# A change to a kernel

A Trainium2 kernel in Tile. Each change is traced through the code before it is run; then its result is given, and at the end why.

## The inputs

From the reference program:

~~~python
D_MODEL = 1024
BATCH = 1
SEQ = 512
DEPTH = 2
DA_HEADS = 4
DA_QK_DIM = 64
DA_V_DIM = 2 * DA_QK_DIM
DA_ROT_DIM = DA_QK_DIM // 4
ROPE_THETA = 500000.0
Q_BLOCK = 128
RET_HEADS = 4
RET_QK_DIM = 32
RET_V_DIM = 2 * RET_QK_DIM
RET_THETA = 10000.0
RET_CHUNK = 128
POOL_GROUPS = 4
POOL_DIM = 64
POOL_WINDOWS = (2, 4, 8, 16)
DA_WIDTH = DA_HEADS * DA_V_DIM
RET_WIDTH = RET_HEADS * RET_V_DIM
POOL_WIDTH = POOL_GROUPS * POOL_DIM
MIX_WIDTH = DA_WIDTH + RET_WIDTH + POOL_WIDTH
SPLIT_SIZES = (DA_HEADS * 2 * DA_QK_DIM, DA_HEADS * 2 * DA_QK_DIM, DA_WIDTH,
               RET_HEADS * RET_QK_DIM, RET_HEADS * RET_QK_DIM, RET_WIDTH, RET_WIDTH,
               POOL_WIDTH)
IN_WIDTH = 2560
D_FF = 2816
CONV_WIDTH = 3
EPS = 1e-6
kernel_name = "hymba_style_diffattn_retention_pool_hybrid"
_drawn_inputs = setup_inputs
def setup_inputs(seed: int = 0) -> dict:
    key = jax.random.key(seed)
    ks = jax.random.split(key, 24)
    f32 = jnp.float32
    def nrm(k, shape, scale):
        return jax.random.normal(k, shape, f32) * scale
    def gain(k, shape):
        return 1.0 + 0.05 * jax.random.normal(k, shape, f32)
    L = DEPTH
    return {
        "x": nrm(ks[0], (BATCH, SEQ, D_MODEL), 1.0),
        "norm_mix_pre": gain(ks[1], (L, D_MODEL)),
        "norm_mix_post": gain(ks[2], (L, D_MODEL)),
        "w_in": nrm(ks[3], (L, D_MODEL, IN_WIDTH), D_MODEL ** -0.5),
        "lambda_q1": nrm(ks[4], (L, DA_QK_DIM), 0.1),
        "lambda_k1": nrm(ks[5], (L, DA_QK_DIM), 0.1),
        "lambda_q2": nrm(ks[6], (L, DA_QK_DIM), 0.1),
        "lambda_k2": nrm(ks[7], (L, DA_QK_DIM), 0.1),
        "diff_subln": gain(ks[8], (L, DA_V_DIM)),
        "ret_norm": gain(ks[9], (L, RET_WIDTH)),
        "pool_w": nrm(ks[10], (L, POOL_GROUPS, POOL_DIM, POOL_DIM), POOL_DIM ** -0.5),
        "pool_scale": 0.5 + 0.1 * jax.random.normal(ks[11], (L, POOL_WIDTH), f32),
        "w_out": nrm(ks[12], (L, MIX_WIDTH, D_MODEL), MIX_WIDTH ** -0.5),
        "norm_mlp_pre": gain(ks[13], (L, D_MODEL)),
        "norm_mlp_post": gain(ks[14], (L, D_MODEL)),
        "w_up": nrm(ks[15], (L, D_MODEL, 2 * D_FF), D_MODEL ** -0.5),
        "conv_w": nrm(ks[16], (L, CONV_WIDTH, 2 * D_FF), CONV_WIDTH ** -0.5),
        "conv_b": nrm(ks[17], (L, 2 * D_FF), 0.02),
        "w_down": nrm(ks[18], (L, D_FF, D_MODEL), D_FF ** -0.5),
    }
def setup_inputs(seed=0):
    import zlib
    import numpy as np
    out = dict(_drawn_inputs(seed))
    spreads = {}
    factors = {}
    for name, (base, spread) in spreads.items():
        noise = np.random.default_rng([zlib.crc32(name.encode()), seed]).standard_normal(out[name].shape)
        drawn = base * np.exp(spread * noise) if base else spread * noise
        out[name] = __import__('jax').numpy.asarray(drawn.astype(out[name].dtype))
    for name, factor in factors.items():
        out[name] = (out[name] * factor).astype(out[name].dtype)
    return out
~~~

## The kernel

This version passes the check below. Parts that the changes do not touch are left out, as marked.

~~~python
# ... lines 1 to 6 stand in the diff
from concourse import mybir
from concourse._compat import with_exitstack
F32 = mybir.dt.float32
F32R = mybir.dt.float32r
I32 = mybir.dt.int32
AF = mybir.ActivationFunctionType
# ... lines 13 to 18 stand in the diff
DEPTH = 2
NT = S // P
KC = D // P
DFF = 2816
# ... lines 23 to 28 left out
NW = 6
NRAW = 3
_CONST_PARTS = [
    ("ident", 128), ("mask", 128), ("decay", 512), ("xi", 128), ("zeta", 4), ("bm", 4),
# ... lines 33 to 40 left out
_PAR_PARTS = [("conv", 44 * 4), ("gmix", 8), ("gmlp", 8), ("subln", 1), ("retn", 2), ("pools", 2), ("pw", 256)]
_PAR_AT = {}
# ... lines 43 to 47 left out
def _constants():
# ... lines 49 to 65 left out
    pos = np.arange(S, dtype=np.float32)
    for name, rot, theta in (("a", 16, 500000.0), ("r", 32, 10000.0)):
# ... lines 68 to 70 left out
        for f, fn in (("cos", np.cos), ("sin", np.sin)):
            t = fn(ang).reshape(NT, P, half).transpose(1, 0, 2)
# ... lines 73 to 80 left out
def tile_trunk(ctx: ExitStack, tc: tile.TileContext, x, win, wout, wup, wdown, gpost, par, lam, const, out):
    nc = tc.nc
    te, ve, se, ge, sy = nc.tensor, nc.vector, nc.scalar, nc.gpsimd, nc.sync
    one = ctx.enter_context(tc.tile_pool(name="one", bufs=1))
    wp = ctx.enter_context(tc.tile_pool(name="wp", bufs=NW))
    rp = ctx.enter_context(tc.tile_pool(name="rp", bufs=NRAW))
    t4p = ctx.enter_context(tc.tile_pool(name="t4p", bufs=2))
# ... lines 88 to 94 stand in the diff
        return f"{s}_{uid[0]}"
    TAGS = {"m": ["m"] * 4, "x": ["s", "s", "b", "o"]}
    BUFS = {"m": 4, "s": 2, "b": 1, "o": 1}
    def bank(tag, shape=(P, 512)):
        return pp.tile(list(shape), F32, tag=tag, name=nm("ps_" + tag), bufs=BUFS[tag])
    ROLES = {"any": list(range(8)), "p0": [0, 1, 2], "p1": [3, 4], "aT": [5, 6], "on": [7]}
    turn = {r: 0 for r in ROLES}
    def t2(role="any", w=512):
        ring = ROLES[role]
        k = ring[turn[role] % len(ring)]
        turn[role] += 1
        return t2p.tile([P, w], F32, tag=f"t2_{k}", name=nm("t2"), padded_shape=[P, 512])
    def t4():
        return t4p.tile([P, D], F32, tag="t4", name=nm("t4"))
    def small(w):
        return sp.tile([P, w], F32, tag="sm", name=nm("sm"), padded_shape=[P, 16])
    def rot_tmp(w):
        return sp.tile([P, w], F32, tag="rt", name=nm("rt"), bufs=2, padded_shape=[P, 256])
    cst = one.tile([P, NCONST], F32, tag="cst", name="cst")
    def C(name):
        lo, hi = _CONST_AT[name]
        return cst[:, lo:hi]
    ident = C("ident")
    xs = one.tile([P, NT, D], F32, tag="xs", name="xs")
    hth = one.tile([P, KC, S], F32R, tag="hth", name="hth")
    htl = one.tile([P, KC, S], F32R, tag="htl", name="htl")
    units = []
    for l in range(DEPTH):
        for s in range(5):
            for j in range(4):
                units.append((win[l, s, j], ("in", l, j)))
# ... lines 126 to 134 left out
    state = {"dma": 0, "split": 0, "free": NW, "space": None}
    params = {}
    def load_params(l):
        t = one.tile([P, NPAR], F32, tag="par", name=nm("par"))
        se.dma_start(t, par[l])
        pr = {k: t[:, lo:hi] for k, (lo, hi) in _PAR_AT.items()}
# ... lines 141 to 149 left out
        ve.tensor_tensor(out=lp.rearrange("p (a d) -> p a d", a=2), in0=lv[:, :, 0, :], in1=lv[:, :, 1, :], op=ALU.mult)
# ... lines 151 to 155 left out
        ve.tensor_tensor(out=nl, in0=le[:, 1:2], in1=le[:, 0:1], op=ALU.subtract)
# ... lines 157 to 164 left out
        r = rp.tile([P, D], F32, tag="raw", name=nm("raw"))
        sy.dma_start(r, units[j][0])
        raws[j] = r
    def emit_split():
        j = state["split"]
# ... lines 170 to 172 left out
        if kind == "out" and i >= KC - 3:
            if state["space"] is None:
                return False
            n = 2 * (i - KC + 3)
            h, lo = state["space"][:, n, :], state["space"][:, n + 1, :]
        else:
            if state["free"] == 0:
                return False
            state["free"] -= 1
            h = wp.tile([P, D], F32R, tag="wh", name=nm("wh"))
            lo = wp.tile([P, D], F32R, tag="wl", name=nm("wl"))
        state["split"] += 1
        r = raws.pop(j)
        if kind == "down":
            se.copy(h, r)
            ve.tensor_tensor(out=lo, in0=r, in1=h.bitcast(F32), op=ALU.subtract)
        else:
            pr = params[l]
            if kind == "out":
                cuts = [(0, D, pr["ws"][:, i:i + 1])]
            else:
                g = pr["gmix" if kind == "in" else "gmlp"]
                cuts = [(c * 512, c * 512 + 512, g[:, 2 * i + c:2 * i + c + 1]) for c in range(2)]
            for a, b, sc in cuts:
                se.activation(h[:, a:b], r[:, a:b], AF.Copy, scale=sc)
# ... lines 198 to 249 stand in the diff
        del halves[j]
        kind, l, i = units[j][1]
        if kind != "out" or i < KC - 3:
            pending.append(2)
    def tick():
        for i in range(len(pending)):
            pending[i] -= 1
        while pending and pending[0] <= 0:
# ... lines 258 to 272 stand in the diff
        ve.tensor_scalar(v, ss, inv_n, EPS, op0=ALU.mult, op1=ALU.add)
        ve.tensor_scalar(hv, ss, 0.5 * inv_n, 0.5 * EPS, op0=ALU.mult, op1=ALU.add)
        ve.tensor_scalar(y.bitcast(I32), v.bitcast(I32), -0.5, RSQRT_MAGIC, op0=ALU.mult, op1=ALU.add)
        for _ in range(3):
            if n == 1:
                ve.tensor_scalar(t, y, y, hv, op0=ALU.mult, op1=ALU.mult)
                ve.tensor_scalar(y, t, 1.5, y, op0=ALU.subtract, op1=ALU.mult)
            else:
                ve.tensor_tensor(out=t, in0=y, in1=y, op=ALU.mult)
                ve.tensor_tensor(out=t, in0=t, in1=hv, op=ALU.mult)
                ve.scalar_tensor_tensor(y, t, 1.5, y, op0=ALU.subtract, op1=ALU.mult)
        return y
    def norm_token(t):
        ss = small(1)
        h = t4()
        se.activation(h, xs[:, t, :], AF.Square, accum_out=ss)
        r = rsqrt(ss, 1, 1.0 / D)
        se.activation(h, xs[:, t, :], AF.Copy, scale=r)
        return h
    def transpose_token(t, h, tags):
        for half in range(2):
            b = bank(tags[half])
            for c in range(4):
                kc = half * 4 + c
                te.transpose(b[:, c * P:(c + 1) * P], h[:, kc * P:(kc + 1) * P], ident)
            bv = b.rearrange("p (c q) -> p c q", c=4)
            dh = hth[:, half * 4:half * 4 + 4, t * P:(t + 1) * P]
            se.copy(dh, bv)
            ve.tensor_tensor(out=htl[:, half * 4:half * 4 + 4, t * P:(t + 1) * P], in0=bv, in1=dh.bitcast(F32), op=ALU.subtract)
    def finish_token(t, ys, gp):
        ss = small(2)
        yg = [t2(), t2()]
        for h in range(2):
            scr = t2()
            se.activation(scr, ys[h], AF.Square, accum_out=ss[:, h:h + 1])
        for h in range(2):
            ve.tensor_tensor(out=yg[h], in0=ys[h], in1=gp[:, h * 512:(h + 1) * 512], op=ALU.mult)
        s1 = small(1)
        ve.tensor_tensor(out=s1, in0=ss[:, 0:1], in1=ss[:, 1:2], op=ALU.add)
        r = rsqrt(s1, 1, 1.0 / D)
        for h in range(2):
            xh = xs[:, t, h * 512:(h + 1) * 512]
            ve.scalar_tensor_tensor(xh, yg[h], r, xh, op0=ALU.mult, op1=ALU.add)
    def load_gain(row):
        g = one.tile([P, D], F32, tag="gain", name=nm("gain"))
# ... lines 318 to 326 stand in the diff
            kc = 2 * j + c
            sl = slice(t * P, (t + 1) * P)
            mm3(ps, hth[:, kc, sl], htl[:, kc, sl], wh[:, c * 512:(c + 1) * 512], wl[:, c * 512:(c + 1) * 512],
                start=(kc == 0), stop=(kc == KC - 1))
    def item_feat(ps, j, ft, u, a=0, b=S):
        wh, wl = halves[u]
        for c in range(2):
            kc = 2 * j + c
            sl = slice(c * 512 + ft * P, c * 512 + (ft + 1) * P)
            mm3(ps[:, a:b], wh[:, sl], wl[:, sl], hth[:, kc, a:b], htl[:, kc, a:b], start=(kc == 0), stop=(kc == KC - 1))
    CHUNKS = {0: (1, range(0, 4)), 1: (2, range(4, 6)), 2: (3, range(6, 7)), 3: (4, range(7, 8))}
    def chunk_tiles(which):
        res = {}
        for w in which:
            tg, ks = CHUNKS[w]
            th = one.tile([P, len(ks), S], F32R, tag=f"ch{tg}", name=nm("ch"))
            tl = one.tile([P, len(ks), S], F32R, tag=f"cl{tg}", name=nm("cl"))
            for c, k in enumerate(ks):
                res[k] = (th, tl, c)
# ... lines 346 to 363 stand in the diff
    emit_dma()
    se.dma_start(cst[:, P:], const[:, P:])
    load_params(0)
    emit_dma()
# ... lines 368 to 383 stand in the diff
    q_order = (0, 1, 2, 3)
    for l in range(DEPTH):
        pr = params[l]
        u0 = unit[0]
        U = one.tile([P, 12 * 512], F32, tag="U", name=nm("U"))
        qT = U[:, 0:2048].rearrange("p (h s) -> p h s", h=4)
        kT = U[:, 2048:4096].rearrange("p (h s) -> p h s", h=4)
        vv = U[:, 4096:6144].rearrange("p (t f) -> p t f", t=4)
        vr = one.tile([P, NT, 256], F32, tag="U4", name=nm("vr"))
        sg = one.tile([P, 2, S], F32, tag="gain", name=nm("sg"))
        rtok = [one.tile([P, 2, 256], F32, tag=f"ch{3 + f}", name=nm("rtok")) for f in range(2)]
        pooled = [one.tile([P, S], F32, tag=f"cl{3 + f}", name=nm("pooled")) for f in range(2)]
        mixc = chunk_tiles([0, 1])
        def rope(src, groups, width, half, cos, sin):
            v = src.rearrange("p (g d) -> p g d", d=width)
            rot = v[:, :, 0:2 * half].rearrange("p g (s e) -> p g s e", s=2)
            n = groups * 2 * half
            shp = [P, groups, 2, half]
            ct, st = rot_tmp(n), rot_tmp(n)
            cv = ct.rearrange("p (g s e) -> p g s e", g=groups, s=2)
            sv = st.rearrange("p (g s e) -> p g s e", g=groups, s=2)
            cb = cos.unsqueeze(1).unsqueeze(1).to_broadcast(shp)
            sb = sin.unsqueeze(1).unsqueeze(1).to_broadcast(shp)
            ve.tensor_tensor(out=cv, in0=rot, in1=cb, op=ALU.mult)
            ve.tensor_tensor(out=sv, in0=rot, in1=sb, op=ALU.mult)
            ve.tensor_tensor(out=v[:, :, 0:half], in0=cv[:, :, 0, :], in1=sv[:, :, 1, :], op=ALU.subtract)
            ve.tensor_tensor(out=v[:, :, half:2 * half], in0=cv[:, :, 1, :], in1=sv[:, :, 0, :], op=ALU.add)
        cosa = C("cosa").rearrange("p (t e) -> p t e", t=NT)
# ... lines 412 to 459 stand in the diff
                          rhs=kT[64 * m:64 * m + 64, h, 0:n], start=True, stop=True)
                ve.tensor_tensor(out=sb[:, n - P:n], in0=sb[:, n - P:n], in1=C("mask"), op=ALU.add)
                ve.tensor_reduce(nm2[:, m:m + 1], sb[:, 0:n], axis=AX.X, op=ALU.max, negate=True)
# ... lines 463 to 470 stand in the diff
            ve.tensor_tensor(out=c2, in0=rc[:, 1:2], in1=pr["nlam"], op=ALU.mult)
# ... lines 472 to 478 stand in the diff
            b = bank("b")
            for k in range(i + 1):
                te.transpose(b[:, k * P:(k + 1) * P], a[:, k * P:(k + 1) * P], ident)
# ... lines 482 to 489 stand in the diff
                o_of[i] = bank("o")
            o = o_of[i]
# ... lines 492 to 498 stand in the diff
                ss = small(4)
                ve.tensor_reduce(ss, sq.rearrange("p (h d) -> p h d", h=4), axis=AX.X, op=ALU.add)
                r = rsqrt(ss, 4, 1.0 / P)
                on = t2("on")
# ... lines 503 to 511 stand in the diff
            dh = th[:, 0:n, i * P:(i + 1) * P]
            se.copy(dh, bv)
            ve.tensor_tensor(out=tl[:, 0:n, i * P:(i + 1) * P], in0=bv, in1=dh.bitcast(F32), op=ALU.subtract)
        def unit_e(i):
# ... lines 516 to 527 stand in the diff
        def ret_1(c):
            tok = rtok[c // 2][:, c % 2, :]
            b = bank("b")
            te.transpose(b[:, 0:P], tok[:, 0:P], ident)
            te.transpose(b[:, P:2 * P], tok[:, P:2 * P], ident)
            w = t4()
            qe, kq, kz = w[:, 0:512], w[:, 512:768], w[:, 768:896]
            ge.memset(qe, 0.0)
            zeta = C("zeta").unsqueeze(2).to_broadcast([P, 4, 32])
            ve.tensor_tensor(out=kz.rearrange("p (h d) -> p h d", h=4), in0=tok[:, 128:256].rearrange("p (h d) -> p h d", h=4), in1=zeta, op=ALU.mult)
            for h in range(4):
                sl = slice(32 * h, 32 * h + 32)
                se.copy(qe[sl, h * P:(h + 1) * P], b[sl, 0:P])
# ... lines 541 to 558 stand in the diff
            if c > 0:
                te.matmul(b[:, 0:256], lhsT=kq[:, P:2 * P], rhs=st_bd[0], start=True, stop=False, skip_group_check=True)
# ... lines 561 to 578 stand in the diff
            ve.tensor_reduce(mu, ob, axis=AX.X, op=ALU.add)
            ve.tensor_scalar(mu, mu, 1.0 / 64, None, op0=ALU.mult)
# ... lines 581 to 588 stand in the diff
            ve.tensor_reduce(ss, sq.rearrange("p (h d) -> p h d", h=4), axis=AX.X, op=ALU.add)
# ... lines 590 to 612 stand in the diff
            def window(dst, src, lag, sl=slice(0, P)):
                ve.tensor_copy(dst[sl, 0:lag], src[sl, 0:lag])
                ve.tensor_tensor(out=dst[sl, lag:S], in0=src[sl, lag:S], in1=src[sl, 0:S - lag], op=ALU.add)
            window(a, u, 1)
            if f == 1:
                window(b2, a, 2)
                window(a, b2, 4)
            window(b2, a, 8 if f else 2, slice(64, 128))
            fx = C("fix").rearrange("p (f e) -> p f e", f=2)
# ... lines 622 to 669 stand in the diff
                banks[s, t] = bank("m")
            u = u0 + 4 * s + j
            (item_feat if s == 4 else item_tok)(banks[s, t], j, t, u)
            if rel:
# ... lines 674 to 688 stand in the diff
                if t not in ys:
# ... lines 690 to 699 stand in the diff
                if hook is not None:
# ... lines 701 to 735 stand in the diff
        conv = pr["conv"].rearrange("p (f c) -> p f c", c=4)
        U2 = one.tile([P, 12, S], F32, tag="U", name=nm("U2"))
        U3 = one.tile([P, 2, S], F32, tag="U4", name=nm("U3"))
        def act32(k):
            return U2[:, k - KC, :] if k < KC + 12 else U3[:, k - KC - 12, :]
        slots = chunk_tiles(range(4))
        gates = {}
        def conv_f(ps, f):
            acc = t2()
            se.activation(acc, ps, AF.Identity, bias=conv[:, f, 3:4], scale=conv[:, f, 2:3])
            ve.scalar_tensor_tensor(acc[:, 1:S], ps[:, 0:S - 1], conv[:, f, 1:2], acc[:, 1:S], op0=ALU.mult, op1=ALU.add)
            ve.scalar_tensor_tensor(acc[:, 2:S], ps[:, 0:S - 2], conv[:, f, 0:1], acc[:, 2:S], op0=ALU.mult, op1=ALU.add)
            return acc
        def up_done(ps, g, ft):
            if ft < 2:
# ... lines 751 to 757 stand in the diff
                gt = gates.pop(k)
                if k < KC:
                    ve.tensor_tensor(out=acc, in0=acc, in1=gt, op=ALU.mult)
                    ah, al, c = slots[k]
                    se.copy(ah[:, c, :], acc)
# ... lines 763 to 769 stand in the diff
            bks = {}
            def up_item(j, ft, a, b, rel, done_):
                if ft not in bks:
                    bks[ft] = bank(tags[ft])
                item_feat(bks[ft], j, ft, u0 + 4 * g + j, a, b)
                if rel:
                    release(u0 + 4 * g + j)
                if done_:
                    up_done(bks[ft], g, ft)
# ... lines 779 to 786 stand in the diff
        split_at = set()
        def prep_act(k):
            if k in slots or k >= NFF:
                return
            dst = (hth, htl, k - KC) if k < 2 * KC else slots[k - 2 * KC]
# ... lines 792 to 798 stand in the diff
                split_at.add(k)
                prep_act(KC + 2 * (k - 2))
                prep_act(KC + 2 * (k - 2) + 1)
        def act_lhs(k, t):
            a, b, c = slots[k]
            return a[:, c, t * P:(t + 1) * P], b[:, c, t * P:(t + 1) * P]
        q_order = (2, 3, 0, 1)
        plan = [(k, t) for pair in ((0, 1), (2, 3)) for k in range(2) for t in pair]
# ... lines 807 to 813 stand in the diff
    import concourse.bacc as _bacc
    import concourse.tile as _tile
    from concourse import mybir as _mybir
    from concourse.bass_utils import run_bass_kernel_spmd as _run
    a = {k: _np.asarray(v) for k, v in inputs.items()}
    L = DEPTH
# ... lines 820 to 822 left out
    pw = _np.zeros((L, P, 256), _np.float32)
    for g in range(4):
        r, f = g % 2, g // 2
        pw[:, 64 * r:64 * r + 64, 128 * f + 64 * r:128 * f + 64 * r + 64] = a["pool_w"][:, g]
    lam = _np.concatenate([a["lambda_q1"], a["lambda_k1"], a["lambda_q2"], a["lambda_k2"]], axis=-1)
    par = _np.concatenate([
        conv, cols(a["norm_mix_pre"]), cols(a["norm_mlp_pre"]), a["diff_subln"][:, :, None],
        cols(a["ret_norm"]), cols(a["pool_scale"]), pw], axis=-1)
    win = a["w_in"].reshape(L, 4, 2, P, 5, 512).transpose(0, 4, 1, 3, 2, 5).reshape(L, 5, 4, P, D)
    wup = a["w_up"].reshape(L, 4, 2, P, 2, NG, 256).transpose(0, 5, 1, 3, 2, 4, 6).reshape(L, NG, 4, P, D)
    gpost = _np.stack([a["norm_mix_post"], a["norm_mlp_post"]], axis=1).reshape(2 * L, D)
    feed = {
        "x": a["x"].reshape(S, D), "win": win, "wout": a["w_out"].reshape(L, KC, P, D), "wup": wup,
        "wdown": a["w_down"].reshape(L, NFF, P, D), "gpost": gpost, "par": par, "lam": lam, "cst": _constants(),
# ... lines 837 to 839 left out
    for name, v in feed.items():
        v = _np.ascontiguousarray(v)
        arrays[f"in_{name}"] = v
        args.append(nc.dram_tensor(f"in_{name}", v.shape, _mybir.dt.from_np(v.dtype), kind="ExternalInput").ap())
    args.append(nc.dram_tensor("out_0", (S, D), _mybir.dt.float32, kind="ExternalOutput").ap())
# ... lines 845 to 848 left out
~~~

## The check

Each version is built for the chip and then run in the instruction-level simulator with its race detector on. The run must end, and the outputs must be finite and agree with the reference within bounds. A version can fail by a data race, a semaphore race, a deadlock, NaN or inf, wrong values, a read of memory that it has not written, or a refusal by the build. The simulator fills memory that was never written with NaN and refuses most reads of bytes that still belong to an earlier tile. Tile gives a tile its slot at its first write; tiles of one tag take their slots in the order in which the code first writes them, while other ready work may be reordered; a deadlock over slots is found when the kernel is built. The race detector takes semaphore waits and drains, with what follows from them, as order. Queue order serves between TensorE's matmuls and transposes, except in the row-tile case below; on another engine it does not order a compute instruction's write after an earlier compute instruction's read, whatever the distance. It also counts as data races, when nothing orders them, two engines on one PSUM bank and 32-partition quadrant, reads included; two matmuls from different row tiles of one tiling mode into one bank and quadrant; and two Pool instructions in which different Q7 cores both read or both write the same 16 partitions, the cores being counted from each operand's start partition. A wait on an engine's compute instruction covers its earlier compute instructions. Most reads of SBUF or PSUM bytes last written under another tensor's name are refused, padding included.

## Change 1, to the kernel above

~~~diff
--- before.py
+++ after.py
@@ -1,6 +1,6 @@
 import math
 from collections import deque
-from contextlib import ExitStack
+from contextlib import ExitStack, contextmanager
 import numpy as np
 import concourse.bass as bass
 import concourse.tile as tile
@@ -13,6 +13,7 @@
 ALU = mybir.AluOpType
 AX = mybir.AxisListType
 PSUM = bass.MemoryType.PSUM
+ORDER = mybir.DependencyInfo(mybir.DependencyClass.NoSync, mybir.DependencyReason.SCHED_ONLY)
 P = 128
 D = 1024
 S = 512
@@ -88,7 +89,6 @@
     t2p = ctx.enter_context(tc.tile_pool(name="t2p", bufs=1))
     sp = ctx.enter_context(tc.tile_pool(name="sp", bufs=12))
     pp = ctx.enter_context(tc.tile_pool(name="pp", bufs=1, space=PSUM))
-    ctx.enter_context(tc.manual_schedule())
     uid = [0]
     def nm(s):
         uid[0] += 1
@@ -198,52 +198,7 @@
                 ve.scalar_tensor_tensor(lo[:, a:b], r[:, a:b], sc, h[:, a:b].bitcast(F32), op0=ALU.mult, op1=ALU.subtract)
         halves[j] = (h, lo)
         emit_dma()
-        chain(clk["p"], A(D), V(D))
         return True
-    clk = {"p": 0.0, "v": 0.0, "s": 0.0}
-    done = {}
-    tasks = []
-    bank_free = {"s": [0.0, 0.0], "b": [0.0], "o": [0.0]}
-    def on_pe(cost, *needs):
-        clk["p"] = max([clk["p"]] + [done[k] for k in needs]) + cost
-        return clk["p"]
-    def chain(t, *ops):
-        for e, c in ops:
-            t = clk[e] = max(clk[e], t + 0.1) + c
-        return t
-    def V(n, small=0):
-        return ("v", 0.2 + n / 960.0 + 0.2 * small)
-    def A(n):
-        return ("s", 0.25 + n / 1400.0)
-    class Task:
-        def __init__(self, key, fn, needs=(), banks=()):
-            self.key, self.fn, self.needs, self.banks = key, fn, list(needs), banks
-        def ready(self):
-            if not all(k in done for k in self.needs):
-                return False
-            t = max([done[k] for k in self.needs] + [sorted(bank_free[b])[n - 1] for b, n in self.banks] + [0.0])
-            return t <= clk["p"]
-        def emit(self):
-            tasks.remove(self)
-            for k in self.needs:
-                force(k)
-            for b, n in self.banks:
-                clk["p"] = max(clk["p"], sorted(bank_free[b])[n - 1])
-            on_pe(0.0, *self.needs)
-            self.fn()
-            assert self.key in done, self.key
-    def frees(b, t):
-        r = bank_free[b]
-        r[r.index(min(r))] = t
-    def force(key):
-        if key not in done:
-            next(t for t in tasks if t.key == key).emit()
-    def side():
-        while True:
-            t = next((t for t in tasks if t.ready()), None)
-            if t is None:
-                return
-            t.emit()
     pending = deque()
     def release(j):
         assert j in halves
@@ -258,15 +213,28 @@
             pending.popleft()
             state["free"] += 1
         emit_split()
-    def main(cost, fn, u, needs=()):
-        side()
-        for k in needs:
-            force(k)
+    STEP = 200
+    clock = [10 * STEP]
+    @contextmanager
+    def at(p):
+        old = tc.cur_priority
+        tc.cur_priority = int(p)
+        yield
+        tc.cur_priority = old
+    line = []
+    def mm(*a, **k):
+        r = te.matmul(*a, **k)
+        if line:
+            tc.add_manual_dep(r.ins, line[-1].ins.name, ORDER, reason="order of main groups")
+        line.append(r)
+        return r
+    def main(fn, u):
         while u not in halves:
             assert emit_split()
-        on_pe(cost, *needs)
-        fn()
-        tick()
+        with at(clock[0]):
+            fn()
+            tick()
+        clock[0] += STEP
     def rsqrt(ss, n, inv_n):
         w = small(4 * n)
         v, hv, y, t = (w[:, i * n:(i + 1) * n] for i in range(4))
@@ -318,9 +286,9 @@
         se.dma_start(g, gpost[row:row + 1, :].to_broadcast([P, D]))
         return g
     def mm3(ps, lh, ll, rh, rl, start, stop):
-        te.matmul(ps, lhsT=lh, rhs=rh, start=start, stop=False)
-        te.matmul(ps, lhsT=lh, rhs=rl, start=False, stop=False)
-        te.matmul(ps, lhsT=ll, rhs=rh, start=False, stop=stop)
+        mm(ps, lhsT=lh, rhs=rh, start=start, stop=False)
+        mm(ps, lhsT=lh, rhs=rl, start=False, stop=False)
+        mm(ps, lhsT=ll, rhs=rh, start=False, stop=stop)
     def item_tok(ps, j, t, u):
         wh, wl = halves[u]
         for c in range(2):
@@ -346,18 +314,6 @@
         return res
     def load_x(t):
         se.dma_start(xs[:, t, :], x[t * P:(t + 1) * P, :])
-    h_tiles = {}
-    def start_token(t):
-        h_tiles[t] = norm_token(t)
-        done["h", t] = 0.0
-    def transpose_task(key, t, tags):
-        def fn():
-            transpose_token(t, h_tiles.pop(t), tags)
-            done[key] = chain(on_pe(0.9), A(512), V(512), V(512))
-            for tg in tags:
-                if tg in bank_free:
-                    frees(tg, done[key])
-        tasks.insert(0, Task(key, fn, [("h", t)], [(b, tags.count(b)) for b in sorted(set(tags)) if b in bank_free]))
     se.dma_start(cst[:, 0:P], const[:, 0:P])
     load_x(0)
     load_x(1)
@@ -368,16 +324,12 @@
     emit_dma()
     load_x(2)
     load_x(3)
-    start_token(0)
-    start_token(1)
     for t in range(2):
-        transpose_task(("hT", 0, t), t, (("s", "s"), ("b", "o"))[t])
-        force(("hT", 0, t))
+        transpose_token(t, norm_token(t), (("s", "s"), ("b", "o"))[t])
     emit_split()
     emit_split()
     for t in (2, 3):
-        start_token(t)
-        transpose_task(("hT", 0, t), t, (("s", "s"), ("b", "o"))[t - 2])
+        transpose_token(t, norm_token(t), (("s", "s"), ("b", "o"))[t - 2])
     for _ in range(NW - 2):
         emit_split()
     unit = [0]
@@ -412,48 +364,36 @@
         sina = C("sina").rearrange("p (t e) -> p t e", t=NT)
         cosr = C("cosr").rearrange("p (t e) -> p t e", t=NT)
         sinr = C("sinr").rearrange("p (t e) -> p t e", t=NT)
-        toks = deque()
-        def qk_done(ps, t, dst, scale, key):
-            while len(toks) >= 2:
-                force(toks.popleft())
+        def qk_done(ps, t, dst, scale):
             tok = t4()[:, 0:512]
             se.copy(tok, ps)
             rope(tok, 8, 64, 8, cosa[:, t, :], sina[:, t, :])
-            done["rope", key] = chain(clk["p"], A(512), V(128), V(128), V(64), V(64))
-            def tr():
+            with at(task_p - STEP):
                 b = bank("b")
                 for h in range(4):
                     te.transpose(b[:, h * P:(h + 1) * P], tok[:, h * P:(h + 1) * P], ident)
                 se.activation(dst[:, :, t * P:(t + 1) * P], b.rearrange("p (h q) -> p h q", h=4), AF.Copy, scale=scale)
-                done[key] = chain(on_pe(0.44), A(512))
-                frees("b", done[key])
-            tasks.insert(0, Task(key, tr, [("rope", key)], [("b", 1)]))
-            toks.append(key)
         def v_done(ps, t):
             se.copy(vv[:, t, :], ps)
-            done["v", l, t] = chain(clk["p"], A(512))
         def r_done(ps, t):
             tok = rtok[t // 2][:, t % 2, :]
             se.copy(tok, ps[:, 0:256])
             se.copy(vr[:, t, :], ps[:, 256:512])
             rope(tok, 8, 32, 16, cosr[:, t, :], sinr[:, t, :])
-            done["r", l, t] = chain(clk["p"], A(256), A(256), V(256), V(256), V(128), V(128))
         def gu_done(ps, ft):
             if ft < 2:
                 th = t2("p1")
                 se.activation(th, ps, AF.Tanh, scale=0.5)
                 ve.scalar_tensor_tensor(sg[:, ft, :], th, 1.0, ps, op0=ALU.add, op1=ALU.mult)
-                done["gu", l, ft] = chain(clk["p"], A(512), V(512))
             else:
                 se.copy(pooled[ft - 2], ps)
-                done["gu", l, ft] = chain(clk["p"], A(512))
         pa, aT_of, o_of = {}, {}, {}
+        busy = []
         def unit_a(h, i):
             n = (i + 1) * P
             nm2 = small(2)
             sm2 = small(2)
             ptiles = []
-            t0 = t1 = 0.0
             for m in range(2):
                 sb = bank("s")
                 te.matmul(sb[:, 0:n], lhsT=qT[64 * m:64 * m + 64, h, i * P:(i + 1) * P],
@@ -463,8 +403,6 @@
                 p = t2(f"p{m}")
                 se.activation(p[:, 0:n], sb[:, 0:n], AF.Exp, bias=nm2[:, m:m + 1], accum_out=sm2[:, m:m + 1])
                 ptiles.append(p)
-                t1 = chain(on_pe(n / 597.0), V(128), V(n), A(n + 140))
-                frees("s", t1)
             rc = small(2)
             ve.reciprocal(rc, sm2)
             c2 = small(1)
@@ -472,7 +410,6 @@
             se.activation(ptiles[1][:, 0:n], ptiles[1][:, 0:n], AF.Copy, scale=c2)
             ve.scalar_tensor_tensor(ptiles[0][:, 0:n], ptiles[0][:, 0:n], rc[:, 0:1], ptiles[1][:, 0:n], op0=ALU.mult, op1=ALU.add)
             pa[h, i] = ptiles[0]
-            done["A", l, h, i] = chain(t1, V(0), V(0), A(n), V(n))
         def unit_b(h, i):
             n = (i + 1) * P
             a = pa.pop((h, i))
@@ -482,8 +419,6 @@
             aT = t2("aT")
             se.copy(aT[:, 0:n], b[:, 0:n])
             aT_of[h, i] = aT
-            done["B", l, h, i] = chain(on_pe(0.11 * (i + 1)), A(n))
-            frees("b", done["B", l, h, i])
         def unit_c(h, i):
             aT = aT_of.pop((h, i))
             if h == 0:
@@ -492,7 +427,6 @@
             for k in range(i + 1):
                 te.matmul(o[:, h * P:(h + 1) * P], lhsT=aT[:, k * P:(k + 1) * P], rhs=vv[:, k, h * P:(h + 1) * P],
                           start=(k == 0), stop=(k == i))
-            t = on_pe(0.22 * (i + 1))
             if h == 3:
                 sq = t2("p1")
                 se.activation(sq, o, AF.Square)
@@ -503,9 +437,6 @@
                 ve.tensor_tensor(out=on.rearrange("p (h d) -> p h d", h=4), in0=o.rearrange("p (h d) -> p h d", h=4),
                                  in1=r.unsqueeze(2).to_broadcast([P, 4, P]), op=ALU.mult)
                 o_of[i] = on
-                t = chain(t, A(512), V(512), V(0, 12), V(512))
-                frees("o", t)
-            done["C", l, h, i] = t
         def to_mix(b, kc0, n, i):
             bv = b[:, 0:n * P].rearrange("p (c q) -> p c q", c=n)
             th, tl, _ = mixc[kc0]
@@ -516,12 +447,9 @@
             on = o_of.pop(i)
             b = bank("b")
             for h in range(4):
-                te.transpose(b[:, h * P:(h + 1) * P], on[:, h * P:(h + 1) * P], ident)
+                r = te.transpose(b[:, h * P:(h + 1) * P], on[:, h * P:(h + 1) * P], ident)
+            busy.append(r)
             to_mix(b, 0, 4, i)
-            done["E", l, i] = chain(on_pe(0.44), A(512), V(512))
-            frees("b", done["E", l, i])
-            if i == NT - 1:
-                state["space"] = one.tile([P, 6, D], F32R, tag="U", name=nm("U_w"))
         ret = {}
         st_bd = [None]
         on_of = {}
@@ -541,18 +469,11 @@
             ve.tensor_copy(kq[:, 0:P], b[:, P:2 * P])
             ve.tensor_tensor(out=kq[:, P:2 * P], in0=b[:, 0:P], in1=C("xi"), op=ALU.mult)
             ret[c] = (qe, kq, kz)
-            t = on_pe(0.22)
-            tv = chain(t, V(128), V(128), V(128))
-            t = max(tv, chain(t, A(0), A(0), A(0), A(0)))
-            done["R1", l, c] = t
-            frees("b", t)
         def ret_2(c):
             qe, kq, kz = ret[c]
             b = bank("b")
             te.matmul(b, lhsT=kq[:, 0:P], rhs=qe, start=True, stop=True)
             ve.tensor_tensor(out=qe, in0=b, in1=C("decay"), op=ALU.mult)
-            done["R2", l, c] = chain(on_pe(0.86), V(512))
-            frees("b", done["R2", l, c])
         def ret_3(c):
             ind, kq, kz = ret.pop(c)
             b = bank("b")
@@ -561,18 +482,14 @@
             for h in range(4):
                 te.matmul(b[:, 64 * h:64 * h + 64], lhsT=ind[:, h * P:(h + 1) * P], rhs=vr[:, c, 64 * h:64 * h + 64],
                           start=(c == 0), stop=True, skip_group_check=True)
-            t = on_pe(1.7 + (0.43 if c else 0.0))
             if c < NT - 1:
                 bu = bank("s")
                 te.matmul(bu[:, 0:256], lhsT=kz, rhs=vr[:, c, :], start=True, stop=True)
                 ns = one.tile([P, 256], F32, tag="state", name=nm("state"), bufs=2)
                 bm = C("bm").unsqueeze(2).to_broadcast([P, 4, 64])
                 ve.tensor_tensor(out=ns.rearrange("p (h d) -> p h d", h=4), in0=bu[:, 0:256].rearrange("p (h d) -> p h d", h=4), in1=bm, op=ALU.mult)
-                t = chain(on_pe(0.43), V(256))
-                frees("s", t)
                 if c > 0:
                     ve.scalar_tensor_tensor(ns, st_bd[0], C("cd"), ns, op0=ALU.mult, op1=ALU.add)
-                    t = chain(t, V(256))
                 st_bd[0] = ns
             ob = b[:, 0:256].rearrange("p (h d) -> p h d", h=4)
             mu = small(4)
@@ -581,8 +498,6 @@
             oc = kq
             ov = oc.rearrange("p (h d) -> p h d", h=4)
             ve.tensor_tensor(out=ov, in0=ob, in1=mu.unsqueeze(2).to_broadcast([P, 4, 64]), op=ALU.subtract)
-            t = chain(t, V(256), V(0), V(256))
-            frees("b", t)
             sq = t2("p1", 256)
             se.activation(sq, oc, AF.Square)
             ss = small(4)
@@ -590,23 +505,20 @@
             r = rsqrt(ss, 4, 1.0 / 64)
             ve.tensor_tensor(out=ov, in0=ov, in1=r.unsqueeze(2).to_broadcast([P, 4, 64]), op=ALU.mult)
             on_of[c] = oc
-            done["R3", l, c] = chain(t, A(256), V(256), V(0, 12), V(256))
         def ret_4(c):
             oc = on_of.pop(c)
             b = bank("b")
             for f in range(2):
-                te.transpose(b[:, f * P:(f + 1) * P], oc[:, f * P:(f + 1) * P], ident)
+                r = te.transpose(b[:, f * P:(f + 1) * P], oc[:, f * P:(f + 1) * P], ident)
+            busy.append(r)
             tmp = t2("p1", 256)
             tv = tmp.rearrange("p (f q) -> p f q", f=2)
             sl = slice(c * P, (c + 1) * P)
             ve.tensor_tensor(out=tv, in0=b[:, 0:256].rearrange("p (f q) -> p f q", f=2), in1=sg[:, :, sl], op=ALU.mult)
-            t = chain(on_pe(0.22), V(256))
-            frees("b", t)
             th, tl, _ = mixc[4]
             dh = th[:, :, sl]
             se.copy(dh, tv)
             ve.tensor_tensor(out=tl[:, :, sl], in0=tv, in1=dh.bitcast(F32), op=ALU.subtract)
-            done["R4", l, c] = chain(t, A(256), V(256))
         def pool_f(f):
             u = pooled[f]
             a, b2 = t2("p0"), t2("p0")
@@ -622,48 +534,35 @@
             for sl, w in ((slice(0, 64), a), (slice(64, 128), b2)):
                 ve.tensor_tensor(out=w[sl, 0:16], in0=w[sl, 0:16], in1=fx[sl, f, :], op=ALU.mult)
                 ve.scalar_tensor_tensor(u[sl, :], w[sl, :], C("winv")[sl, f:f + 1], u[sl, :], op0=ALU.mult, op1=ALU.subtract)
-            done["P", l, f] = chain(clk["p"], *([V(512)] * (6 if f else 4)))
         def pool_mm(f):
             b = bank("b")
-            te.matmul(b, lhsT=pr["pw"][:, f * P:(f + 1) * P], rhs=pooled[f], start=True, stop=True)
+            r = te.matmul(b, lhsT=pr["pw"][:, f * P:(f + 1) * P], rhs=pooled[f], start=True, stop=True)
+            busy.append(r)
             mixc.update(chunk_tiles([2 + f]))
             dh, dl, _ = mixc[6 + f]
             se.copy(dh[:, 0, :], b)
             ve.tensor_tensor(out=dl[:, 0, :], in0=b, in1=dh[:, 0, :].bitcast(F32), op=ALU.subtract)
-            done["PM", l, f] = chain(on_pe(0.86), A(512), V(512))
-            frees("b", done["PM", l, f])
-        order = [(h, i) for i in range(NT) for h in range(4)]
-        for n, (h, i) in enumerate(order):
-            if n >= 2:
-                tasks.append(Task(("C", l, *order[n - 2]), lambda a=order[n - 2]: unit_c(*a),
-                                  [("B", l, *order[n - 2])] + [("v", l, t) for t in range(order[n - 2][1] + 1)]
-                                  + ([("C", l, *order[n - 3])] if n >= 3 else [])
-                                  + ([("E", l, order[n - 2][1] - 1)] if order[n - 2][0] == 3 and order[n - 2][1] else []),
-                                  [("o", 1)] if order[n - 2][0] == 0 else []))
-            if n >= 1:
-                tasks.append(Task(("B", l, *order[n - 1]), lambda a=order[n - 1]: unit_b(*a),
-                                  [("A", l, *order[n - 1])] + ([("C", l, *order[n - 3])] if n >= 3 else []), [("b", 1)]))
-            if h == 2 and i > 0:
-                tasks.append(Task(("E", l, i - 1), lambda i=i - 1: unit_e(i), [("C", l, 3, i - 1)], [("b", 1)]))
-            tasks.append(Task(("A", l, h, i), lambda a=(h, i): unit_a(*a),
-                              [(w, l, t) for w in ("tq", "tk") for t in range(i + 1)]
-                              + ([("B", l, *order[n - 3])] if n >= 3 else []) + ([("A", l, *order[n - 1])] if n else []), [("s", 2)]))
-        last = order[-2:]
-        tasks.append(Task(("C", l, *last[0]), lambda: unit_c(*last[0]), [("B", l, *last[0]), ("C", l, 1, 3)]))
-        tasks.append(Task(("B", l, *last[1]), lambda: unit_b(*last[1]), [("A", l, *last[1]), ("C", l, 1, 3)], [("b", 1)]))
-        tasks.append(Task(("C", l, *last[1]), lambda: unit_c(*last[1]), [("B", l, *last[1]), ("C", l, *last[0]), ("E", l, 2)]))
-        tasks.append(Task(("E", l, 3), lambda: unit_e(3), [("C", l, 3, 3)], [("b", 1)]))
-        for c in range(NT):
-            tasks.append(Task(("R4", l, c), lambda c=c: ret_4(c), [("R3", l, c), ("gu", l, 0), ("gu", l, 1)], [("b", 1)]))
-            tasks.append(Task(("R3", l, c), lambda c=c: ret_3(c), [("R2", l, c)] + ([("R3", l, c - 1)] if c else []), [("b", 1), ("s", 1)]))
-            tasks.append(Task(("R2", l, c), lambda c=c: ret_2(c), [("R1", l, c)], [("b", 1)]))
-            tasks.append(Task(("R1", l, c), lambda c=c: ret_1(c), [("r", l, c)] + [("tk", l, t) for t in range(NT)]
-                              + ([("R4", l, c - 2)] if c >= 2 else []), [("b", 1)]))
-        for f in range(2):
-            tasks.append(Task(("PM", l, f), lambda f=f: pool_mm(f), [("P", l, f)] + [("R1", l, c) for c in range(NT)], [("b", 1)]))
-            tasks.append(Task(("P", l, f), lambda f=f: pool_f(f), [("gu", l, 2 + f), ("B", l, 3, 3)]))
-        dones = [lambda ps, t: qk_done(ps, t, qT, 0.125, ("tq", l, t)), lambda ps, t: qk_done(ps, t, kT, 1.0, ("tk", l, t)),
-                 v_done, r_done, gu_done]
+        def attention():
+            for i in range(NT):
+                for h in range(4):
+                    unit_a(h, i)
+                    unit_b(h, i)
+                    unit_c(h, i)
+                unit_e(i)
+        def retention():
+            for c in range(NT):
+                ret_1(c)
+                ret_2(c)
+                ret_3(c)
+        def gated():
+            for c in range(NT):
+                ret_4(c)
+        def pooling():
+            for f in range(2):
+                pool_f(f)
+            for f in range(2):
+                pool_mm(f)
+        dones = [lambda ps, t: qk_done(ps, t, qT, 0.125), lambda ps, t: qk_done(ps, t, kT, 1.0), v_done, r_done, gu_done]
         banks = {}
         def in_item(s, j, t, rel):
             if (s, t) not in banks:
@@ -674,15 +573,25 @@
                 release(u)
             if j == 3:
                 dones[s](banks.pop((s, t)), t)
+        task_p = clock[0] + 16 * STEP
         for s in range(5):
             od = q_order if s == 0 else range(NT)
             for pair in (od[0:2], od[2:4]):
                 for j in range(4):
                     for t in pair:
-                        need = [("hT", 2 * l, t)] if s == 0 else [("hT", 2 * l, x) for x in range(NT)] if s == 4 else []
-                        main(1.3, lambda: in_item(s, j, t, t == od[3]), u0 + 4 * s + j, need)
+                        main(lambda: in_item(s, j, t, t == od[3]), u0 + 4 * s + j)
+                if s == 4:
+                    with at(task_p + (8 + 2 * pair[0]) * STEP):
+                        (pooling if pair[0] else gated)()
+            if s == 2:
+                with at(task_p):
+                    attention()
+                state["space"] = one.tile([P, 6, D], F32R, tag="U", name=nm("U_w"))
+            if s == 3:
+                with at(task_p + 6 * STEP):
+                    retention()
         unit[0] += 20
-        def project(kn, lhs, plan, tags, u0, stage, gain, needs, last=False, hook=None):
+        def project(kn, lhs, plan, tags, u0, gain, last=False, hook=None, after={}):
             ys = {}
             gp = None
             def item(k, t, rel):
@@ -690,10 +599,15 @@
                     ys[t] = [bank(tg) for tg in tags[t]]
                 lh, ll = lhs(k, t)
                 wh, wl = halves[u0 + k]
+                r = None
                 for a, w, first in ((lh, wh, True), (lh, wl, False), (ll, wh, False)):
                     for h in range(2):
-                        te.matmul(ys[t][h], lhsT=a, rhs=w[:, h * 512:(h + 1) * 512],
+                        m = mm(ys[t][h], lhsT=a, rhs=w[:, h * 512:(h + 1) * 512],
                                   start=(k == 0 and first), stop=(k == kn - 1 and w is wh and a is ll))
+                        r = r or m
+                if k == 0:
+                    for x in after.get(t, ()):
+                        tc.add_manual_dep(r.ins, x.ins.name, ORDER, reason="banks")
                 if rel:
                     release(u0 + k)
             for n, (k, t) in enumerate(plan):
@@ -701,35 +615,22 @@
                     hook(k)
                 if k == kn - 1 and gp is None:
                     gp = gain()
-                main(1.3, lambda: item(k, t, all(kk != k for kk, _ in plan[n + 1:])), u0 + k, needs(k, t))
+                main(lambda: item(k, t, all(kk != k for kk, _ in plan[n + 1:])), u0 + k)
                 if k < kn - 1:
                     continue
-                finish_token(t, ys[t], gp)
-                tt = chain(clk["p"], A(600), A(600), V(0), V(0, 9), V(512), V(512))
-                for tg in tags[t]:
-                    if tg in bank_free:
-                        frees(tg, tt)
-                if last:
-                    sy.dma_start(out[t * P:(t + 1) * P, :], xs[:, t, :])
-                else:
-                    if len(h_tiles) >= 2:
-                        force(("hT", stage, next(iter(h_tiles))))
-                    h_tiles[t] = norm_token(t)
-                    done["h", t] = chain(tt, A(D + 140), V(0, 9), A(D))
-                    transpose_task(("hT", stage, t), t, tags[t])
+                with at(clock[0] - STEP):
+                    finish_token(t, ys[t], gp)
+                    if last:
+                        sy.dma_start(out[t * P:(t + 1) * P, :], xs[:, t, :])
+                    else:
+                        transpose_token(t, norm_token(t), tags[t])
         def mix_lhs(k, t):
             a, b, c = mixc[k]
             return a[:, c, t * P:(t + 1) * P], b[:, c, t * P:(t + 1) * P]
-        def mix_needs(k, t):
-            return [("E", l, t)] if k < 4 else [("R4", l, t)] if k < 6 else [("PM", l, k - 6)]
-        def mix_gain():
-            for c in range(NT):
-                force(("R4", l, c))
-            return load_gain(2 * l)
         plan = [(k, t) for k in range(KC) for t in (0, 1)] + [(k, t) for k in range(4) for t in (2, 3)]
         plan += [(k, t) for t in (2, 3) for k in range(4, KC)]
         project(KC, mix_lhs, plan, {0: ("m", "m"), 1: ("m", "m"), 2: ("s", "s"), 3: ("b", "o")},
-                unit[0], 2 * l + 1, mix_gain, lambda k, t: mix_needs(k, t) + [("E", l, NT - 1)] * (k >= KC - 3) + [("R4", l, c) for c in range(NT) if t > 1])
+                unit[0], lambda: load_gain(2 * l), after={2: busy, 3: busy})
         state["space"] = None
         unit[0] += KC
         gain2 = load_gain(2 * l + 1)
@@ -751,7 +652,6 @@
                 acc = conv_f(ps, 2 * g + ft)
                 se.activation(acc, acc, AF.Gelu_apprx_tanh)
                 gates[2 * g + ft] = acc
-                chain(clk["p"], A(512), V(512), V(512), A(512))
             else:
                 k = 2 * g + ft - 2
                 acc = conv_f(ps, NFF + k)
@@ -763,7 +663,6 @@
                     ve.tensor_tensor(out=al[:, c, :], in0=acc, in1=ah[:, c, :].bitcast(F32), op=ALU.subtract)
                 else:
                     ve.tensor_tensor(out=act32(k), in0=acc, in1=gt, op=ALU.mult)
-                chain(clk["p"], A(512), V(512), V(512), V(512))
         u0 = unit[0]
         for g in range(NG):
             tags = ["m"] * 4 if g % 2 == 0 else ["s", "s", "b", "o"]
@@ -779,8 +678,7 @@
             for a, b in ((0, 256), (256, 512)) if g == 0 else ((0, S),):
                 for j in range(4):
                     for ft in range(4):
-                        need = [("hT", 2 * l + 1, t) for t in range(a // P, b // P)] if g == 0 else []
-                        main((b - a) / 394.0, lambda: up_item(j, ft, a, b, b == S and ft == 3, b == S and j == 3), u0 + 4 * g + j, need)
+                        main(lambda: up_item(j, ft, a, b, b == S and ft == 3, b == S and j == 3), u0 + 4 * g + j)
         unit[0] += 4 * NG
         if l + 1 < DEPTH:
             load_params(l + 1)
@@ -792,7 +690,6 @@
             src = act32(k)
             se.copy(dst[0][:, dst[2], :], src)
             ve.tensor_tensor(out=dst[1][:, dst[2], :], in0=src, in1=dst[0][:, dst[2], :].bitcast(F32), op=ALU.subtract)
-            chain(clk["p"], A(512), V(512))
             slots[k] = dst
         def hook(k):
             if k >= 2 and k not in split_at:
@@ -807,7 +704,7 @@
         plan += [(k, t) for k in range(2, NFF - 4) for t in range(NT)]
         plan += [(k, t) for t in q_order for k in range(NFF - 4, NFF)]
         project(NFF, act_lhs, plan, {0: ("s", "s"), 1: ("b", "o"), 2: ("m", "m"), 3: ("m", "m")},
-                unit[0], 2 * l + 2, lambda: gain2, lambda k, t: [], l == DEPTH - 1, hook)
+                unit[0], lambda: gain2, l == DEPTH - 1, hook)
         unit[0] += NFF
 def kernel(**inputs):
     import numpy as _np
~~~

### Trace

1. Hunks in order, no judgement.
- Imports: `contextmanager`; `ORDER`, a NoSync dependency record.
- `tc.manual_schedule()` goes, so Tile's scheduler may reorder ready work.
- The clock model (`clk`, `done`, `tasks`, `Task`, `force`, `side`) goes. `at(p)` sets `tc.cur_priority`; `mm` chains the main matmuls; `main` loses its `needs`.
- `mm3` uses `mm`.
- Start: the `h_tiles` tasks become direct `transpose_token(t, norm_token(t), ...)` calls (tag `t4`, banks `s`, `b`, `o`).
- `qk_done`: the transposes are emitted inline in bank `b`.
- `unit_a` to `unit_e`: bookkeeping removed; the last transpose goes into `busy`; `U_w` moves to the `s == 2` branch.
- `ret_1` to `ret_4`, `pool_f`, `pool_mm`: bookkeeping removed; `busy` entries added.
- The task list is replaced by `attention`, `retention`, `gated`, `pooling`, called after fixed stages.
- `project`: `after` edges instead of `needs`; `finish_token`, `norm_token` and `transpose_token` inline.
- Up and down phases: `chain` calls removed, `main` calls shortened.

2. Names. `mm`, `line`, `clock`, `at` are defined before `main` and `mm3` use them. `task_p` is assigned before the stage loop, and the closure `qk_done` runs only inside that loop. The lambdas over `s, j, t` are called at once by `main`. `busy` is made per layer. Printed lines leave no use of a deleted name.

3. The manual edges. `tc.add_manual_dep(r.ins, line[-1].ins.name, ...)` names the newer matmul first and the older second; the `after` edges do likewise, with the group's first matmul `r` and an earlier-traced `x`. Both use the same direction, from later to earlier code, so by themselves they close no loop. They are NoSync, but both ends are TensorE instructions; data ordering is left to Tile's tracked dependencies.

4. Start of the kernel. Tag `t4` has two slots (`tile_pool(name="t4p", bufs=2)`). Tokens 0 and 1 take one each; each `h` ends at its own `transpose_token`, which comes directly after. Token 2 reuses slot 0. Banks: token 0 uses `s, s`, token 1 `b, o`, token 2 `s, s`, token 3 `b, o`. In each case the previous readers precede the next first write in code. No held tile here.

5. Stages 0 and 1. `qk_done` takes a `t4`, ropes it, transposes into `b`, then reads `b` into `dst`. Eight calls, each releasing `tok` and `b` before the next call's code. Two `t4` slots and one `b` slot suffice in code order.

6. Attention. `unit_a`, `unit_b`, `unit_c` run per head: two `s` banks, one `b`, and `o` held over four heads. For i = 0, `o` is last read by the `on` product at h = 3, then `unit_e(0)` takes `b`. For i = 1 a new `o` follows. `aT` alternates 5 and 6. `on` has the single tag `t2_7`, read by `unit_e(i)` before i + 1 writes it. All serial, so no tile is kept across a needed slot. `U_w` is created after `attention()`, so its first write waits on the tracked readers of `U`.

7. Retention, by hand. Does each `t4` of `ret_1` end inside its own trip? `w = t4()`, with `qe, kq, kz = w[:, 0:512], w[:, 512:768], w[:, 768:896]`. `ret_3` sets `oc = kq`, writes it through `ov`, and stores `on_of[c] = oc`. The reader is in `ret_4`: `te.transpose(b[:, f * P:(f + 1) * P], oc[:, f * P:(f + 1) * P], ident)`. So `w` of chunk c lives until `ret_4(c)`.

8. Where `ret_4` now stands. `retention()` runs `ret_1, ret_2, ret_3` for c = 0, 1, 2, 3. `gated()`, which holds all `ret_4` calls, is called only after the first pair of stage 4. The four tiles w0 to w3 are therefore all first written before any `ret_4` in code, on a tag with two slots.
- c = 0: w0 takes a slot, kept for `ret_4(0)`.
- c = 1: w1 takes the other, kept for `ret_4(1)`.
- c = 2: `ge.memset(qe, 0.0)` and the `kz` product are the first writes of w2; they wait for w0 or w1 to be released, hence at least for a `ret_4`.

9. Could the scheduler pull `ret_4(0)` ahead of `ret_1(2)`? It needs `sg`, which needs stage 4's main matmuls. Those use the `m` banks and are not blocked by retention, so `sg` can arrive. But `ret_4(0)` also takes `b = bank("b")`, and `BUFS` gives `b` one slot. Tiles of one tag get their first write in code order. Between `ret_3(1)` and `ret_4(0)` the code writes the `b` tiles of `ret_1(2)`, `ret_2(2)`, `ret_3(2)` and the three of chunk 3: six tiles that must come first.

10. The loop closed. The `b` of `ret_1(2)` can be written, since its transposes need only `tok`. Its release needs its readers: `se.copy(qe[sl, ...], b[sl, 0:P])`, `ve.tensor_copy(kq[:, 0:P], b[:, P:2 * P])`, and the `xi` product. All of them write w2. So: w2 waits for w0 or w1; those wait for `ret_4(0)` or `ret_4(1)`; each of these waits for `b`; `b` waits for the readers that write w2. Priorities cannot break this.

11. The removed guard. The old `R1` task carried `([("R4", l, c - 2)] if c >= 2 else [])`: chunk 2's `ret_1` came only after `ret_4(0)`, matching two `t4` slots. Nothing in the new code replaces that line; `task_p + 6 * STEP` is only a priority, and `busy` concerns project's banks.

12. Remaining places, briefly. `rtok` under `ch3`/`ch4` is followed by `chunk_tiles([2 + f])` in `pool_mm`, after all `ret_1` reads in code. In the `mix_lhs` call of `project`, tokens 0 and 1 use `m`, tokens 2 and 3 use `s, s` and `b, o`, with `busy` ahead. `load_gain` takes tag `gain` from `sg` after the `gated()` readers. `state` has two buffers and each is used by the next chunk only. The moved calls bring no new memory format or operand kind.

13. Weighing. The slot cycle in layer 0 does not depend on timing: two `t4` slots, four `w` tiles held to `ret_4`, one `b` bank in code order. A deadlock over slots is found while the kernel is being built, before any race or value could be seen. The forecast is a deadlock.

Verdict before the run: it deadlocks (chance of passing: 4 in 100).

### Result

The version deadlocked.

~~~text
DeadlockException: Deadlock detected!
Tile par_726_4128 (needed by I-4129, InstDMACopy from kernel.py::139) is waiting for a slot of tag 'par' of pool 'one' (bufs=1); all of that tag's slots are held by par_2_86.
Tile t4_367_1600 (needed by I-1601, InstMemset from kernel.py::463) is waiting for a slot of tag 't4' of pool 't4p' (bufs=2); all of that tag's slots are held by t4_347_1506, t4_357_1552.
Tile ps_m_424_1900 (needed by I-1902, InstMatmult from kernel.py::226) is waiting for a slot of tag 'm' of pool 'pp' (bufs=4); all of that tag's slots are held by ps_m_384_1688, ps_m_388_1701, ps_m_421_1888, ps_m_422_1889.
Tile wh_459_2130 (needed by I-2132, InstActivation from kernel.py::197) is waiting for a slot of tag 'wh' of pool 'wp' (bufs=6); all of that tag's slots are held by wh_341_1483, wh_385_1695, wh_401_1798, wh_404_1816, wh_407_1835, wh_427_1918.
Tile raw_461_2136 (needed by I-2137, InstDMACopy from kernel.py::166) is waiting for a slot of tag 'raw' of pool 'rp' (bufs=3); all of that tag's slots are held by raw_423_1898, raw_426_1910, raw_429_1924.
If the tiles on a line above must be live at the same time, raise bufs= for their tag or give some of them another tag.
  line 742, in kernel: with _tile.TileContext(nc) as tc:
~~~

## Trying a fix

Steps 7 to 10 found it: `t4_367_1600`, waiting at I-1601's memset, is likely chunk 2's `w`; `t4_347_1506` and `t4_357_1552` are chunks 0 and 1, kept by `oc = kq`. The result needs storage outside `t4`; `rtok`, dead after `ret_1`, fits and leaves `retention` early.

~~~diff
--- before.py
+++ after.py
@@ -496,5 +496,5 @@
             ve.tensor_reduce(mu, ob, axis=AX.X, op=ALU.add)
             ve.tensor_scalar(mu, mu, 1.0 / 64, None, op0=ALU.mult)
-            oc = kq
+            oc = rtok[c // 2][:, c % 2, :]
             ov = oc.rearrange("p (h d) -> p h d", h=4)
             ve.tensor_tensor(out=ov, in0=ob, in1=mu.unsqueeze(2).to_broadcast([P, 4, 64]), op=ALU.subtract)
~~~

Each `w` now ends inside `ret_3`, so two `t4` slots serve four chunks. The 256 columns of `rtok` are written again only after `ret_1(c)` has read them, and no space is added. `rtok` now lasts until `ret_4`, which precedes `pool_mm`'s reuse of `ch3` and `ch4` in code. The waits on `m`, `wh`, `raw` and `par` should clear as followers. The risk left is a second fault in the freed schedule. Chance of passing: 77 in 100.

The patched version passed the check.

The run confirms that `oc` in `rtok` removes the loop and that the check finds no second fault behind it; the patched version was not run on a chip. The patch cures the fault, with `retention` still in its early place. `rtok` is kept until `ret_4`, but `pool_mm` already waits there through the one-slot tag `b`, so the code shows no overlap given up. The names bear out the chunk owners: the printed code of `ret_1` to `ret_3` takes ten names for each of these chunks, and `t4_347`, `t4_357` and `t4_367` are ten apart; a chunk before them would have to include the number of `wh_341`, which `retention` does not create.

## Why change 1 failed

The deciding rule, from the check's text and the message, is that tiles of one tag are first written in code order and a slot is freed only after its last readers. Before the change, the need `("R4", l, c - 2)` in the `R1` task kept at most two `w` tiles waiting for `ret_4`, as many as tag `t4` has slots.

On a chip. The build stops while the instructions are being ordered, so no program exists and nothing reaches a chip.

The trace in hindsight. The forecast of a deadlock was right. Steps 7, 8, 10 and 11 decided it, with the count of six `b` tiles in step 9. The message confirms the tag, the two holders and the waiting memset, and the patched version, which only moves `oc` off `t4`, passes.

Step 9 is false in "so `sg` can arrive". The p1 ring is `[3, 4]`. Attention takes 5 p1 tiles for each i, 20 in all, so the four `sq` tiles of retention fall on 3, 4, 3, 4 and the two `th` tiles on 3 and 4. Each `th` therefore follows the `sq` of chunk 2 or 3, which cannot be written. This wait was missed, but for `w2` it closes no loop of its own: the transposes of `ret_4(0)` that free `w0` read `oc` and not `sg`. The `b` path closes the loop by itself.

To carry over. When explicit needs are removed or calls are moved, count for each tag how many tiles are written before the first reader that frees one, and compare that with the tag's slots. Include the other tags that this reader, and whatever produces its inputs, must pass in code order. More tiles than slots deadlock only where that reader, or something it waits for, must come after the blocked write.
